# A change to a kernel

A Trainium2 kernel in raw Bass. Each change is traced through the code before it is run; then its result is given, and at the end why.

## The inputs

From the reference program:

~~~python
D_MODEL = 1024
BATCH = 1
SEQ = 1024
DEPTH = 1
DEC_BATCH = 1
DEC_SEQ = 64
PAST_LEN = 2048
CHUNK = 64
HEAD_DIM = 64
SWA_HEADS = 8
SWA_KV_HEADS = 2
SWA_GROUP = SWA_HEADS // SWA_KV_HEADS
WINDOW = 128
WIN_CHUNKS = WINDOW // CHUNK
BAND = (WIN_CHUNKS + 1) * CHUNK
FOX_HEADS = 8
FOX_BLOCK = 128
N_BUCKETS = 32
MAX_DISTANCE = 128
D_FF = -(-8 * D_MODEL // (3 * 256)) * 256
EPS = 1e-6
NEG = -1e30
SCALE = HEAD_DIM ** -0.5
FORGET_BIAS = 3.0
QA_W = SWA_HEADS * HEAD_DIM
KVA_W = SWA_KV_HEADS * HEAD_DIM
FOX_W = FOX_HEADS * HEAD_DIM
F_OFF = QA_W + 2 * KVA_W + 3 * FOX_W
N_IN = F_OFF + FOX_HEADS + 2 * D_MODEL
kernel_name = 'hybrid_swa_sink_fox_stream_step'
_drawn_inputs = setup_inputs
def setup_inputs(seed: int = 0) -> dict:
    key = jax.random.key(seed)
    ks = jax.random.split(key, 20)
    f32 = jnp.float32
    def nrm(k, shape, scale):
        return jax.random.normal(k, shape, f32) * scale
    x_prompt = nrm(ks[0], (BATCH, SEQ, D_MODEL), 1.0)
    x_sample = nrm(ks[1], (DEC_BATCH, DEC_SEQ, D_MODEL), 1.0)
    cache_swa_k = nrm(ks[2], (DEPTH, DEC_BATCH, WINDOW, SWA_KV_HEADS, HEAD_DIM), 1.0)
    cache_swa_v = nrm(ks[3], (DEPTH, DEC_BATCH, WINDOW, SWA_KV_HEADS, HEAD_DIM), 1.0)
    cache_fox_k = nrm(ks[4], (DEPTH, DEC_BATCH, PAST_LEN, FOX_HEADS, HEAD_DIM), 1.0)
    cache_fox_v = nrm(ks[5], (DEPTH, DEC_BATCH, PAST_LEN, FOX_HEADS, HEAD_DIM), 1.0)
    cache_fox_logf = jax.nn.log_sigmoid(FORGET_BIAS + nrm(ks[6], (DEPTH, DEC_BATCH, PAST_LEN, FOX_HEADS), 0.3))
    g_mix = 1.0 + nrm(ks[7], (DEPTH, D_MODEL), 0.02)
    w_in = nrm(ks[8], (DEPTH, D_MODEL, N_IN), D_MODEL ** -0.5)
    w_in = w_in.at[:, :, F_OFF:F_OFF + FOX_HEADS].multiply(0.1)
    b_in = nrm(ks[9], (DEPTH, N_IN), 0.02).at[:, F_OFF:F_OFF + FOX_HEADS].add(FORGET_BIAS)
    rel_bias = nrm(ks[10], (N_BUCKETS, SWA_HEADS), 0.1)
    sinks = nrm(ks[11], (DEPTH, SWA_HEADS), 0.5)
    w_oa = nrm(ks[12], (DEPTH, QA_W, D_MODEL), QA_W ** -0.5)
    w_ob = nrm(ks[13], (DEPTH, FOX_W, D_MODEL), FOX_W ** -0.5)
    w_out = nrm(ks[14], (DEPTH, D_MODEL, D_MODEL), D_MODEL ** -0.5)
    g_ffn = 1.0 + nrm(ks[15], (DEPTH, D_MODEL), 0.02)
    w_gu = nrm(ks[16], (DEPTH, D_MODEL, 2 * D_FF), D_MODEL ** -0.5)
    w_down = nrm(ks[17], (DEPTH, D_FF, D_MODEL), D_FF ** -0.5)
    g_final = 1.0 + nrm(ks[18], (D_MODEL,), 0.02)
    return {'x_prompt': x_prompt, 'x_sample': x_sample,
            'cache_swa_k': cache_swa_k, 'cache_swa_v': cache_swa_v,
            'cache_fox_k': cache_fox_k, 'cache_fox_v': cache_fox_v, 'cache_fox_logf': cache_fox_logf,
            'g_mix': g_mix, 'w_in': w_in, 'b_in': b_in, 'rel_bias': rel_bias, 'sinks': sinks,
            'w_oa': w_oa, 'w_ob': w_ob, 'w_out': w_out, 'g_ffn': g_ffn, 'w_gu': w_gu,
            'w_down': w_down, 'g_final': g_final}
def setup_inputs(seed=0):
    import zlib
    import numpy as np
    out = dict(_drawn_inputs(seed))
    spreads = {}
    factors = {'cache_fox_logf': 64.0,
     'g_mix': 2.847,
     'rel_bias': 8.0,
     'sinks': 64.0,
     'g_ffn': 3.899,
     'g_final': 8.402}
    for name, (base, spread) in spreads.items():
        noise = np.random.default_rng([zlib.crc32(name.encode()), seed]).standard_normal(out[name].shape)
        drawn = base * np.exp(spread * noise) if base else spread * noise
        out[name] = __import__('jax').numpy.asarray(drawn.astype(out[name].dtype))
    for name, factor in factors.items():
        out[name] = (out[name] * factor).astype(out[name].dtype)
    return out
~~~

## The kernel

This version passes the check below. Parts that the changes do not touch are left out, as marked.

~~~python
from contextlib import ExitStack
import concourse.bass as bass
from concourse import mybir
F32 = mybir.dt.float32
F32R = mybir.dt.float32r
ALU = mybir.AluOpType
ACT = mybir.ActivationFunctionType
AX_X = mybir.AxisListType.X
P = 128
D = 1024
KD = D // P
SEQ, DEC, PAST = 1024, 64, 2048
T = SEQ + DEC
NPT = SEQ // P
NT = NPT + 1
HD = 64
CHUNK, WINDOW = 64, 128
# ... lines 18 to 21 left out
LOWEST = -3e38
SCALE = HD ** -0.5
N_BUCKETS, MAX_DISTANCE = 32, 128
QA, KA, VA, QB, KB, VB = 0, 4, 5, 6, 10, 14
NZ = 18
# ... lines 27 to 31 left out
THIRDS = [(0, 384), (384, 768), (768, T)]
# ... lines 33 to 40 left out
def rows_of(t):
    return P if t < NPT else DEC
# ... lines 43 to 45 left out
        pieces = groups = 0
# ... lines 47 to 58 left out
        self.n_units, self.n_pieces, self.n_groups = len(units), pieces, groups
# ... lines 60 to 64 left out
def build_program(nc, x_prompt, x_sample, cache_swa_k, cache_swa_v, cache_fox_k, cache_fox_v, cache_fox_logf,
# ... lines 66 to 96 left out
    with ExitStack() as ctx:
        base = (nc.sbuf_base + 63) // 64 * 64
        cursor = [base]
        def place(name, shape, dt=F32, at=None):
            n = 4
            for s in shape[1:]:
                n *= s
            off = cursor[0] if at is None else at
            if at is None:
                cursor[0] += (n + 31) // 32 * 32
            return nc.alloc_sbuf_tensor_at(name, shape, dt, offset=off)
        ident = place("ident", [P, P])
# ... lines 109 to 114 left out
        sink_cur = place("sink_cur", [P, 4])
# ... lines 116 to 134 left out
        zT = place("zT", [P, NZ, T])
        R0 = cursor[0]
        assert R0 + 102400 <= nc.sbuf_usable_end, (R0, nc.sbuf_usable_end)
        h_hi = place("h_hi", [P, KD, T], F32R, at=R0)
        h_lo = place("h_lo", [P, KD, T], F32R, at=R0 + 34816)
        xa = place("xa", [P, 2, D], at=R0 + 69632)
        xn = place("xn", [P, 2, D], at=R0 + 77824)
# ... lines 142 to 149 left out
        neglf = place("neglf", [8, T + PAST], at=R0 + 69632)
        bias_rev = place("bias_rev", [P, 8, 256], at=Z0 + 16 * ROW)
        sprob = place("sprob", [P, 2, SP], at=R0)
        o_tok = place("o_tok", [P, 2, P], at=R0 + 8448)
        negc_p = place("negc_p", [P, 2, SEQ], at=R0 + 9472)
# ... lines 155 to 164 stand in the diff
        kc_raw = place("kc_raw", [P, PAST // P, P], at=R0 + 26112)
        vc = place("vc", [P, PAST // P, P], at=R0 + 34304)
        k_stack = place("k_stack", [P, 2, SEQ], F32R, at=R0 + 42496)
        q_hi = place("q_hi", [P, 2, SEQ], F32R, at=R0 + 50688)
        q_lo = place("q_lo", [P, 2, SEQ], F32R, at=R0 + 58880)
# ... lines 170 to 178 left out
        sel = place("sel", [P, 2, P], at=R0 + 98816)
# ... lines 180 to 202 left out
        ps = ctx.enter_context(nc.psum_tensor("ps", [P, 8, 512], F32))
        sems = {}
        def sem(name):
            if name not in sems:
                sems[name] = ctx.enter_context(nc.semaphore(name))
            return sems[name]
        w_landed = [sem("w_landed0"), sem("w_landed1")]
        w_hi_done, w_lo_done, w_used = sem("w_hi_done"), sem("w_lo_done"), sem("w_used")
# ... lines 211 to 218 left out
        swa_units = []
        for g in range(2):
# ... lines 221 to 227 stand in the diff
                    else:
# ... lines 229 to 240 stand in the diff
                W = P * (t + 1)
                rows, tile = slice(0, P), slice(P * t, P * t + P)
                products = []
                for c in range(0, W, 512):
                    w = min(512, W - c)
                    keys = k_stack[:, e, c:c + w]
                    products.append((rows, c, w, q_hi[:, e, tile], keys, True, False))
                    products.append((rows, c, w, q_lo[:, e, tile], keys, False, c + w < W))
                products.append((rows, P * t, P, ident_r[:, :], causal_r[:, :], False, True))
                fox_units.append(dict(rows=P, v=[vb_tok[:, j, 64 * e:64 * e + 64] for j in range(t + 1)], e=e, t=t, g=0,
                                      both=False, per_bank=4, first=LOWEST,
                                      pieces=[dict(w=W, add=negc_p[:, e, 0:W], products=products)]))
        pieces = []
        for c, w in ((0, 1024), (1024, 512), (1536, 512), (PAST, DEC)):
            products = []
            for b in range(0, w, 512):
                for e in range(2):
                    keys = ks_stack[:, e, c + b:c + b + min(512, w)]
                    rows = slice(0, P)
# ... lines 260 to 264 left out
        fox_units.append(dict(rows=P, v=[vc[:, j, :] for j in range(PAST // P)] + [vk_tok[:, 0, :]], e=0, t=NPT, g=0,
                              both=True, per_bank=3, first=LOWEST, pieces=pieces))
# ... lines 267 to 272 left out
        STAGE_SAMPLE = [g[0] for g in stage].index("sample")
        def highs(n):
# ... lines 275 to 280 stand in the diff
            return sprob[0:u["rows"], u["n"] % 2, :]
        def turned_at(u):
            return 0 if u["both"] else (u["n"] % 2) * T
        def empty_groups(eng, copy, who, plan, tag, it, u):
            n, R, nb = u["n"], u["rows"], u["blocks"]
            mine = [g for g in range(u["group0"], u["group1"]) if plan.emptied(g)[0] == who]
            if mine and n >= 2:
                eng.wait_ge(sem(f"{tag}_o_ready"), it * plan.n_units + (n if u["both"] else n - 1))
# ... lines 289 to 303 left out
        def _(sp):
            def hold():
                sp.sem_inc(sem("sp_hold"), 1)
# ... lines 307 to 321 left out
            def load_x(t):
                if t >= 2:
                    sp.wait_ge(sem("a_xn_ready"), t - 1)
                src = xp[t] if t < NPT else xs_d
# ... lines 326 to 336 left out
            sp.wait_ge(sem("a_lo_ready"), 2 * NT)
# ... lines 338 to 352 left out
                    sp.wait_ge(sem("x_negc_saved"), 16)
# ... lines 354 to 434 left out
        def _(pool):
# ... lines 436 to 466 left out
            pool.wait_ge(sem("negc_ready"), 2)
            pool.dma_start(negc_d, neglf[:, :]).then_inc(sem("x_negc_saved"), 16)
            pool.wait_ge(sem("x_negc_saved"), 16)
# ... lines 470 to 480 left out
            with pool.Fori(0, 4) as it:
# ... lines 482 to 491 left out
                pool.dma_start(pk_fox[:, :, bass.ds(P * it, P)], kb_tok[:, :, :]).then_inc(sem("kv_stored"), 16)
                pool.dma_start(sk_fox[:, bass.ds(P * it, P)], vk_tok[:, 1, :]).then_inc(sem("kv_stored"), 16)
                pool.dma_start(pv_fox[:, :, bass.ds(P * it, P)], vb_tok[:, :, :]).then_inc(sem("kv_stored"), 16)
                pool.dma_start(sv_fox[:, bass.ds(P * it, P)], vk_tok[:, 0, :]).then_inc(sem("kv_stored"), 16)
            for g, (t0, nt, _, _, _) in enumerate(GROUPS):
                for t in range(nt):
                    pool.wait_ge(sem(f"y_ready{g}"), t + 1)
                    dst = yp[t0 + t] if t0 + t < NPT else ys
                    pool.dma_start(dst, yn[0:rows_of(t0 + t), t % 2, :]).then_inc(sem(f"y_stored{g}{t % 2}"), 16)
        @block.scalar
        def _(a):
            def split_hi(n, slot):
                m = (n - slot) // 2 if isinstance(n, int) else None
                a.wait_ge(w_landed[slot], 32 * (m + 1) if m is not None else 16 * (n - slot) + 32)
                if not isinstance(n, int) or n >= 2:
                    a.wait_ge(w_used, n - 1)
                nc.scalar.copy(w_hi[:, slot, :], w_raw[:, slot, :]).then_inc(w_hi_done, 1)
# ... lines 509 to 512 left out
                a.wait_ge(sem(f"{tag}_recip"), t + 1)
                nc.scalar.activation(stat[0:R, t % 8, 3:4], stat[0:R, t % 8, 2:3], ACT.Sqrt).then_inc(sem(f"{tag}_rstd"), 1)
            def norm_hi(dst, R, tag, t, c0):
# ... lines 516 to 522 stand in the diff
                a.wait_ge(sem(f"xa_landed{t % 2}"), 16 * (t // 2 + 1))
                if t >= 2:
                    a.wait_ge(sem("a_turned"), 2 * (t - 1))
                norm_square(xa[0:R, t % 2, :], xn[0:R, t % 2, :], R, "a", t)
            square_a(0)
            for t in range(NT):
# ... lines 529 to 537 stand in the diff
            nc.scalar.activation(expo[:, :], negabs[:, :], ACT.Exp).then_inc(sem("lf_exp"), 1)
            a.wait_ge(sem("lf_step"), 5)
            nc.scalar.activation(logp[:, :], onep[:, :], ACT.Ln).then_inc(sem("lf_ln"), 1)
            def z_evac(n, slot):
                a.wait_ge(w_used, n + 1)
                for s, (c0, c1) in enumerate(THIRDS):
                    nc.scalar.activation(zT[:, bass.ds(n, 1), c0:c1] if not isinstance(n, int) else zT[:, n, c0:c1],
                                         ps[:, 3 * slot + s, 0:c1 - c0], ACT.Identity,
# ... lines 546 to 557 left out
            def attention(plan, tag, it, sink, between=None):
                U = plan.units
                def exp(u):
                    n, R, W = u["n"], u["rows"], u["width"]
                    a.wait_ge(sem(f"{tag}_m_ready"), it * plan.n_units + n + 1)
# ... lines 563 to 566 left out
                    nc.scalar.activation(probs, probs, ACT.Exp,
                                         bias=negm[0:R, n % 4:n % 4 + 1], accum_out=rowsum[0:R, n % 4:n % 4 + 1]) \
                        .then_inc(sem(f"{tag}_p_ready"), 1)
                exp(U[0])
                for u in U[:plan.n_steps]:
                    if u["n"] + 1 < plan.n_steps:
                        exp(U[u["n"] + 1])
                    empty_groups(a, nc.scalar.copy, "act", plan, tag, it, u)
                    if between:
                        between(u["n"])
                if plan.tail:
# ... lines 578 to 586 stand in the diff
            nc.scalar.copy(causal_r[:, :], causal[:, :]).then_inc(sem("x_consts_act"), 1)
            for e in range(2):
                rows = slice(64 * e, 64 * e + 64)
                nc.scalar.copy(causal_s[rows, :], causal[rows, rows]).then_inc(sem("x_consts_act"), 1)
            for q in (qs_hi, qs_lo):
                for e in range(2):
                    nc.scalar.mul(q[:, e, :], ident[:, :], 0.0).then_inc(sem("x_consts_act"), 1)
            def stage_hi(it, n):
# ... lines 595 to 600 left out
                elif kind == "cache":
                    for e in range(2):
                        rows = slice(64 * e, 64 * e + 64)
                        ins = nc.scalar.copy(ks_stack[rows, e, 512 * x:512 * x + 512], ps[rows, bank, :])
                else:
                    for e in range(2):
                        nc.scalar.mul(qs_hi[:, e, DEC * e:DEC * e + DEC], ps[:, bank, DEC * e:DEC * e + DEC], SCALE)
                        rows = slice(64 * e, 64 * e + 64)
                        ins = nc.scalar.copy(ks_stack[rows, e, PAST:PAST + DEC], zT[rows, bass.ds(KB + it, 1), SEQ:T])
                ins.then_inc(sem("x_hi"), 1)
            with a.Fori(0, 4) as it:
                for e in range(2):
                    rows = slice(64 * e, 64 * e + 64)
# ... lines 614 to 618 left out
            for g, (t0, nt, tok0, ntok, slices) in enumerate(GROUPS):
# ... lines 620 to 663 left out
                def square_d(t):
                    R = rows_of(t0 + t)
                    a.wait_ge(sem(f"{tag}_x1"), nt + t + 1)
# ... lines 667 to 671 left out
                        a.wait_ge(sem(f"y_stored0{parity}"), 16 * ((GROUPS[0][1] + 1 - parity) // 2))
                square_d(0)
                for t in range(nt):
# ... lines 675 to 681 stand in the diff
                    if not first:
                        a.wait_ge(sem(f"e{g}_act"), len(slices) * (f - 1))
                    for s, (c0, c1) in enumerate(slices):
                        nc.scalar.activation(silu[:, par, c0:c1], ps[:, 4 * par + s, 0:c1 - c0], ACT.Silu) \
# ... lines 686 to 691 left out
                def act_hi(m, kt, par, first):
                    if not first:
                        a.wait_ge(w_used, b + OFF_F + m - 1)
                    src = act[:, bass.ds(kt, 2), 0:ntok] if not isinstance(kt, int) else act[:, kt:kt + 2, 0:ntok]
                    nc.scalar.copy(as_hi[:, par, :, 0:ntok], src).then_inc(sem(f"f{g}_ahi"), 1)
                a.wait_ge(sem(f"e{g}_act"), len(slices) * NFF)
                act_hi(0, 0, 0, True)
                for half in range(2):
                    n0 = b + OFF_F + 11 * half
                    last = g == 1 and half == 1
# ... lines 702 to 726 left out
        def _(v):
# ... lines 728 to 731 left out
            def norm_recip(R, tag, t):
                s = stat[0:R, t % 8, :]
                v.wait_ge(sem(f"{tag}_square"), t + 1)
                nc.vector.tensor_scalar(s[:, 1:2], s[:, 0:1], 1.0 / D, EPS, ALU.mult, ALU.add).then_inc(sem(f"{tag}_mean"), 1)
                v.wait_ge(sem(f"{tag}_mean"), t + 1)
                nc.vector.reciprocal(s[:, 2:3], s[:, 1:2]).then_inc(sem(f"{tag}_recip"), 1)
            def norm_scale(dst, x_ap, g_row, R, tag, t):
                v.wait_ge(sem(f"{tag}_rstd"), t + 1)
                nc.vector.scalar_tensor_tensor(out=dst, in0=x_ap, scalar=stat[0:R, t % 8, 3:4], in1=g_row[0:R, :],
                                               op0=ALU.mult, op1=ALU.mult).then_inc(sem(f"{tag}_xn_ready" if tag[0] != "y" else f"y_ready{tag[1]}"), 1)
            def norm_lo(dst_lo, dst_hi, R, tag, t, c0):
# ... lines 743 to 749 stand in the diff
            nc.vector.memset(logit[:, :], 0.0).then_inc(sem("dve_fill"), 1)
            norm_recip(P, "a", 0)
            v.wait_ge(gmix_landed, 16)
            for t in range(NT):
                R = rows_of(t)
# ... lines 755 to 763 stand in the diff
            v.wait_ge(sem("wf_split"), 1)
            nc.vector.tensor_tensor(wf_lo[:, :, :], wf_raw[:, :, :], wf_hi[:, :, :].bitcast(F32), ALU.subtract) \
# ... lines 766 to 770 left out
            nc.vector.tensor_tensor(lg[:, 0:NPT, :], ps[:, 6, 0:NPT * 8].rearrange("p (t h) -> p t h", h=8),
                                    bf_rows[:, :].unsqueeze(1).broadcast_to([P, NPT, 8]), ALU.add).then_inc(sem("lf_step"), 1)
# ... lines 773 to 775 left out
            nc.vector.scalar_tensor_tensor(out=negabs[:, :], in0=logit[:, :], scalar=-1.0, in1=logit[:, :],
                                           op0=ALU.mult, op1=ALU.min).then_inc(sem("lf_step"), 2)
            v.wait_ge(sem("lf_exp"), 1)
            nc.vector.tensor_scalar(onep[:, :], expo[:, :], 1.0, None, ALU.add).then_inc(sem("lf_step"), 1)
            v.wait_ge(sem("lf_step"), 5)
            nc.vector.scalar_tensor_tensor(out=expo[:, :], in0=onep[:, :], scalar=1.0, in1=expo[:, :],
                                           op0=ALU.subtract, op1=ALU.subtract).then_inc(sem("lf_step"), 1)
            v.wait_ge(sem("lf_step"), 6)
            v.wait_ge(sem("lf_ln"), 1)
            nc.vector.tensor_tensor(logp[:, :], logp[:, :], expo[:, :], ALU.subtract).then_inc(sem("lf_step"), 1)
# ... lines 786 to 801 left out
            for c0, c1 in ((0, SEQ), (SEQ, SEQ + PAST + DEC)):
                nc.vector.tensor_tensor_scan(neglf[:, c0:c1], one[0:8, :].broadcast_to([8, c1 - c0]), neglf[:, c0:c1],
                                             0.0, ALU.mult, ALU.add).then_inc(sem("scan"), 1)
            v.wait_ge(sem("scan"), 2)
            nc.vector.tensor_copy(rinv[0:8, 0:1], neglf[:, SEQ + PAST + DEC - 1:]).then_inc(sem("negc_ready"), 1)
            v.wait_ge(sem("negc_ready"), 1)
            nc.vector.tensor_scalar(neglf[:, SEQ:], neglf[:, SEQ:], rinv[0:8, 0:1], None, ALU.subtract) \
                .then_inc(sem("negc_ready"), 1)
# ... lines 810 to 814 left out
            nc.vector.memset(bias[0:CHUNK, :, WINDOW + CHUNK:256], NEG).then_inc(sem("bias_evac"), 1)
            nc.vector.memset(bias[CHUNK:P, :, 0:CHUNK], NEG).then_inc(sem("bias_evac"), 1)
            with v.Fori(1, NZ // 2) as i:
                split_lo(2 * i + 1, 1)
                split_lo(2 * i + 2, 0)
            v.wait_ge(sem("z_evac"), 3 * NZ)
# ... lines 821 to 831 stand in the diff
                    .then_inc(sem("s_prep_evac"), 1)
            v.wait_ge(sem("s_prep_pe"), 3)
# ... lines 834 to 845 stand in the diff
            def attention(plan, tag, it, sink, dst_block, between=None):
                U = plan.units
                self_n = [0]
                n_self = plan.n_units * (2 if sink else 1)
# ... lines 850 to 853 left out
                def scores(u):
                    n, R = u["n"], u["rows"]
                    if n >= 2:
                        v.wait_ge(sem(f"{tag}_pt_ready"), it * plan.n_groups + U[n - 1 if u["both"] else n - 2]["group1"])
                    col = 0
                    for c, piece in enumerate(u["pieces"]):
# ... lines 860 to 862 left out
                        src = ps[0:R, 2 * (pc % 2):2 * (pc % 2) + 2, :].rearrange("p b c -> p (b c)")
                        nc.vector.tensor_tensor_reduce(
                            out=score_room(u)[:, col:col + w], in0=src[:, 0:w], in1=piece["add"],
                            scale=1.0, scalar=u["first"], op0=ALU.add, op1=ALU.max,
# ... lines 867 to 869 left out
                    nc.vector.tensor_reduce(negm[0:R, n % 4:n % 4 + 1], maxpart[0:R, n % 4, 0:len(u["pieces"])], AX_X,
                                            ALU.max, negate=True).then_inc(sem(f"{tag}_m_ready"), 1)
# ... lines 872 to 882 stand in the diff
                            ins = nc.vector.tensor_scalar(o_tok[rows, tl, 0:HD], ps[rows, 6, HD * h:HD * h + HD], rinv[rows, c],
                                                          None, ALU.mult)
                    else:
                        ins = nc.vector.tensor_scalar(o_tok[0:R, tl, 64 * e:64 * e + 64], ps[0:R, 6, 0:HD], rinv[0:R, c], None,
                                                      ALU.mult)
                    ins.then_inc(sem(f"{tag}_o_evac"), 1)
                def turn_back(u):
# ... lines 890 to 892 left out
                    if u["both"]:
                        for h in range(2):
                            rows = slice(64 * h, 64 * h + 64)
# ... lines 896 to 917 left out
                if plan.tail:
                    empty_groups(v, nc.vector.tensor_copy, "dve", plan, tag, it, U[-1])
# ... lines 920 to 945 stand in the diff
                    v.wait_ge(sem("x_stage_pe"), it * N_STAGE + n + 1)
                    ins = nc.vector.tensor_copy(x[:, 4 * c:4 * c + 4, :], ps[:, bank, :].rearrange("p (t c) -> p t c", t=4))
                else:
                    v.wait_ge(sem("x_hi"), it * highs(N_STAGE) + highs(n + 1))
                    if kind == "q":
                        ins = scaled_rest(q_lo[:, x, 512 * c:512 * c + 512], ps[:, bank, :], q_hi[:, x, 512 * c:512 * c + 512])
# ... lines 952 to 975 left out
            for g, (t0, nt, tok0, ntok, slices) in enumerate(GROUPS):
# ... lines 977 to 1020 left out
                def residual(half, done, name):
                    v.wait_ge(w_used, done)
                    for t in range(nt):
                        R = rows_of(t0 + t)
                        part = x1[0:R, t, 512 * half:512 * half + 512]
                        nc.vector.tensor_tensor(part, ps[0:R, (half * nt + t) % 6, :], part, ALU.add).then_inc(sem(name), 1)
# ... lines 1027 to 1030 left out
                v.wait_ge(sem(f"x1_landed{g}"), 16 * nt)
# ... lines 1032 to 1034 left out
                residual(1, b + OFF_D + 8, f"d{g}_x1")
                tag = f"d{g}"
                norm_recip(rows_of(t0), tag, 0)
                v.wait_ge(sem("grow_landed"), 32)
                for t in range(nt):
                    R = rows_of(t0 + t)
# ... lines 1041 to 1047 stand in the diff
                    for s, (c0, c1) in enumerate(slices):
                        dst = act[:, bass.ds(f, 1), c0:c1]
                        nc.vector.tensor_tensor(dst, ps[:, 4 * par + 2 + s, 0:c1 - c0], silu[:, par, c0:c1], ALU.mult) \
# ... lines 1051 to 1065 left out
                def act_lo(m, kt, par):
                    v.wait_ge(sem(f"f{g}_ahi"), m + 1)
                    nc.vector.tensor_tensor(as_lo[:, par, :, 0:ntok], act[:, bass.ds(kt, 2), 0:ntok],
                                            as_hi[:, par, :, 0:ntok].bitcast(F32), ALU.subtract).then_inc(sem(f"f{g}_alo"), 1)
# ... lines 1070 to 1094 left out
        def _(pe):
# ... lines 1096 to 1099 left out
            def t_block(slot, kts, bank0, slices, x_hi, x_lo, ready=None):
                hi, lo = v8(w_hi, slot), v8(w_lo, slot)
                for s, (c0, c1) in enumerate(slices):
                    if ready is not None:
                        ready(s)
                    for k in kts:
                        last = split_product(ps[:, bank0 + s, 0:c1 - c0], hi[:, k, :], lo[:, k, :], x_hi[:, k, c0:c1],
                                             x_lo[:, k, c0:c1], k == kts[0], k == kts[-1])
                return last
# ... lines 1109 to 1127 stand in the diff
                R = rows_of(t)
                for k in range(KD):
                    last = split_product(ps[0:R, 6, 8 * t:8 * t + 8], h_hi[:, k, P * t:P * t + R], h_lo[:, k, P * t:P * t + R],
                                         wf_hi[:, k, :], wf_lo[:, k, :], k == 0, k == KD - 1)
            last.then_inc(sem("f_pe"), 1)
            def z_block(n, slot):
# ... lines 1134 to 1138 left out
                t_block(slot, range(KD), 3 * slot, THIRDS, h_hi, h_lo).then_inc(w_used, 1)
# ... lines 1140 to 1145 left out
            for n, tiles in enumerate(groups):
                if n >= 2:
                    pe.wait_ge(sem("turn_lf_dve"), n - 1)
                for j, src in enumerate(tiles):
                    R = src.shape[0]
                    last = nc.tensor.transpose(ps[0:8, 6 + n % 2, P * j:P * j + R], src, ident[0:R, 0:R])
# ... lines 1152 to 1163 left out
            for q in range(2):
                for j in range(4):
                    t = 4 * q + j
                    last = nc.tensor.transpose(ps[:, 4 + q, P * j:P * j + P], zT[:, VA, P * t:P * t + P], ident[:, :])
                last.then_inc(sem("s_prep_pe"), 1)
# ... lines 1169 to 1171 left out
            nc.tensor.transpose(ps[:, 6, 2 * P:3 * P], zT[:, KA, SEQ - P:SEQ], ident[:, :]).then_inc(sem("s_prep_pe"), 1)
            pe.wait_ge(sem("swa_cache_landed"), 32)
            nc.tensor.transpose(ps[:, 7, 0:P], ck_sb[:, :], ident[:, :]).then_inc(sem("s_prep_pe"), 1)
            def hold():
                pe.sem_inc(sem("pe_hold"), 1)
            def attention(plan, tag, it, between=None):
                U = plan.units
                def scores(u):
                    for c, piece in enumerate(u["pieces"]):
# ... lines 1181 to 1184 left out
                        for rows, col, w, lhsT, rhs, start, stop in piece["products"]:
                            last = nc.tensor.matmul(ps[rows, 2 * (pc % 2) + col // 512, col % 512:col % 512 + w], lhsT, rhs,
                                                    start=start, stop=stop)
                        last.then_inc(sem(f"{tag}_s_ready"), 1)
                def turn(u):
                    n, R, nb = u["n"], u["rows"], u["blocks"]
                    pe.wait_ge(sem(f"{tag}_p_ready"), it * plan.n_units + n + 1)
                    for g in range(u["group0"], u["group1"]):
# ... lines 1193 to 1197 left out
                        for blk in range(b0, min(b0 + u["per_bank"], nb)):
                            K = u["v"][blk].shape[0]
                            last = nc.tensor.transpose(ps[0:K, 4 + g % 2, (blk - b0) * R:(blk - b0) * R + R],
                                                       score_room(u)[:, P * blk:P * blk + K], ident[0:R, 0:R])
                        last.then_inc(sem(f"{tag}_pt_ready"), 1)
                def outputs(u):
# ... lines 1204 to 1213 left out
                    for blk, val in enumerate(u["v"]):
                        K = val.shape[0]
                        p0 = turned_at(u) + blk * R
                        last = nc.tensor.matmul(ps[0:R, 6, 0:w], probT[0:K, p0:p0 + R], val,
# ... lines 1218 to 1220 left out
                    R, tl = u["rows"], u["tile"]
# ... lines 1222 to 1248 left out
                turn_outputs(u)
                if plan.tail:
# ... lines 1251 to 1259 stand in the diff
            def stage_pe(it, n):
                kind, x, c, bank = stage[n]
# ... lines 1262 to 1275 left out
                if kind == "q":
                    last = nc.tensor.matmul(ps[:, bank, :], sel[:, x, :], zT[:, bass.ds(QB + it, 1), 512 * c:512 * c + 512],
                                            start=True, stop=True)
                elif kind == "tok":
                    for j in range(4):
                        last = nc.tensor.transpose(ps[:, bank, P * j:P * j + P], cur[:, c, P * j:P * j + P], ident[:, :])
                elif kind == "cache":
                    for j in range(4):
                        last = nc.tensor.transpose(ps[:, bank, P * j:P * j + P], kc_raw[:, 4 * x + j, :], ident[:, :])
                else:
# ... lines 1286 to 1288 left out
                    for j in range(2):
                        last = nc.tensor.transpose(ps[0:DEC, bank, P + P * j:2 * P + P * j], cur_s[:, j, :], ident[:, :])
# ... lines 1291 to 1302 left out
            for g, (t0, nt, tok0, ntok, slices) in enumerate(GROUPS):
# ... lines 1304 to 1310 left out
                def c_block(j, n, slot, first):
# ... lines 1312 to 1326 left out
                    t_block(slot, range(4, 8), 6, slices, ab_hi, ab_lo).then_inc(w_used, 1)
# ... lines 1328 to 1332 left out
                def token_products(slot, half, first, last_k, l_hi, l_lo, k_of):
                    hi, lo = v2(w_hi, slot), v2(w_lo, slot)
                    for q in range(2):
                        for t in range(nt):
# ... lines 1337 to 1339 left out
                            last = split_product(ps[0:R, (half * nt + t) % 6, :], lh, ll, hi[:, q, :], lo[:, q, :],
                                                 first and q == 0, last_k and q == 1)
                    return last
                pe.wait_ge(sem(f"c{g}_lo"), KD)
                for half in range(2):
                    for c in range(4):
                        n = b + OFF_D + 4 * half + c
                        pe.wait_ge(w_lo_done, n + 1)
                        if half == 1 and c == 0 and 2 * nt > 6:
# ... lines 1349 to 1354 stand in the diff
                def e_block(f, n, par, first):
                    pe.wait_ge(w_lo_done, n + 1)
                    if not first:
                        pe.wait_ge(sem(f"e{g}_act"), ns * (f - 1))
                    t_block(0, range(KD), 4 * par, slices, h2_hi, h2_lo).then_inc(w_used, 1)
                    pe.wait_ge(w_lo_done, n + 2)
                    t_block(1, range(KD), 4 * par + 2, slices, h2_hi, h2_lo).then_inc(w_used, 1)
# ... lines 1362 to 1367 left out
                for half in range(2):
                    n0 = b + OFF_F + 11 * half
                    def f_chunk(n, m, slot, first, last_k):
                        pe.wait_ge(w_lo_done, n + 1)
                        pe.wait_ge(sem(f"f{g}_alo"), m + 1)
                        token_products(slot, half, first, last_k, lambda k: as_hi[:, slot, k, :], lambda k: as_lo[:, slot, k, :], 0) \
                            .then_inc(w_used, 1)
                    if half == 1 and 2 * nt > 6:
                        pe.wait_ge(sem(f"f{g}_evac"), 2 * nt - 6)
# ... lines 1377 to 1411 left out
~~~

## The check

Each version is built for the chip and then run in the instruction-level simulator with its race detector on. The run must end, and the outputs must be finite and agree with the reference within bounds. A version can fail by a data race, a semaphore race, a deadlock, NaN or inf, wrong values, a read of memory that it has not written, or a refusal by the build. The simulator fills memory that was never written with NaN and refuses most reads of bytes that still belong to an earlier tile. The race detector takes semaphore waits and drains, with what follows from them, as order. Queue order serves between TensorE's matmuls and transposes, except in the row-tile case below; on another engine it does not order a compute instruction's write after an earlier compute instruction's read, whatever the distance. It also counts as data races, when nothing orders them, two engines on one PSUM bank and 32-partition quadrant, reads included; two matmuls from different row tiles of one tiling mode into one bank and quadrant; and two Pool instructions in which different Q7 cores both read or both write the same 16 partitions, the cores being counted from each operand's start partition. A wait on an engine's compute instruction covers its earlier compute instructions. Most reads of SBUF or PSUM bytes last written under another tensor's name are refused, padding included.

## Change 1, to the kernel above

~~~diff
--- before.py
+++ after.py
@@ -155,10 +155,12 @@
         negc_s = place("negc_s", [P, PAST + DEC], at=R0 + 17664)
         probT = place("probT", [P, 2 * T], at=Z0 + KA * ROW)
         bias_cur = place("bias_cur", [P, 4, 256], at=R0 + 26112)
-        qa_cur = place("qa_cur", [P, 2, T], at=R0 + 51200)
-        ka_dup = place("ka_dup", [P, 2, T + WINDOW], at=R0 + 67584)
+        qa_hi = place("qa_hi", [P, 4, T], F32R, at=R0 + 30208)
+        qa_lo = place("qa_lo", [P, 4, T], F32R, at=R0 + 47616)
+        sel_a = place("sel_a", [P, 2, P], at=R0 + 65024)
+        ka_stack = place("ka_stack", [P, 2, T + WINDOW], F32R, at=R0 + 67584)
         va_tok = place("va_tok", [P, NT + 1, P], at=R0 + 77312)
-        ka_cur = place("ka_cur", [P, T + WINDOW], at=R0 + 82432)
+        ka_cur = place("ka_cur", [P, T + WINDOW], F32R, at=R0 + 82432)
         va_cur = place("va_cur", [P, NT + 1, HD], at=R0 + 87296)
         ka_out = place("ka_out", [P, 2, P], at=R0 + 89856 + 0)
         ck_sb = place("ck_sb", [P, P], at=R0 + 90880)
@@ -221,7 +223,6 @@
             for t in range(NT):
                 for e in range(2):
                     R = rows_of(t)
-                    lo, hi = 64 * e, 64 * e + 64
                     if t < NPT:
                         a, b, c0 = (P * (t - 1), P * (t + 1), 0) if t else (0, P, P)
                         v = [va_cur[:, j, :] for j in range(max(t - 1, 0), t + 1)]
@@ -229,12 +230,12 @@
                         a, b, c0 = SEQ, T + WINDOW, 0
                         v = [va_cur[:, NPT, :], va_cur[0:DEC, NPT + 1, :]]
                     w = b - a
+                    tile, head = slice(P * t, P * t + R), 2 * g + e
                     swa_units.append(dict(
-                        rows=R, v=v, e=e, t=t, g=g, both=False, per_bank=4,
-                        first=sink_cur[0:R, 2 * g + e:2 * g + e + 1],
-                        pieces=[dict(w=w, add=bias_cur[0:R, 2 * g + e, c0:c0 + w],
-                                     products=[(slice(0, R), 0, w, qa_cur[lo:hi, g, P * t:P * t + R], ka_cur[lo:hi, a:b],
-                                                True, True)])]))
+                        rows=R, v=v, e=e, t=t, g=g, both=False, per_bank=4, first=sink_cur[0:R, head:head + 1],
+                        pieces=[dict(w=w, add=bias_cur[0:R, head, c0:c0 + w],
+                                     products=[(slice(0, R), 0, w, qa_hi[:, head, tile], ka_cur[:, a:b], True, False),
+                                               (slice(0, R), 0, w, qa_lo[:, head, tile], ka_cur[:, a:b], False, True)])]))
         fox_units = []
         for t in range(NPT):
             for e in range(2):
@@ -275,6 +276,8 @@
             return sum(g[0] != "tok" for g in stage[:n])
         def pieces_before(it, plan, u):
             return it * plan.n_pieces + u["piece1"]
+        def norm_bank(t, q):
+            return 6 - 2 * (t % 2) + q
         def score_room(u):
             if u["both"]:
                 return sprob[:, :, :].rearrange("p b c -> p (b c)")
@@ -516,7 +519,7 @@
                 for q in range(2):
                     a.wait_ge(sem(f"{tag}_turned"), 2 * t + q + 1)
                     nc.scalar.copy(dst[:, 4 * q:4 * q + 4, c0:c0 + R],
-                                   ps[:, 6 + q, :].rearrange("p (k c) -> p k c", k=4)[:, :, 0:R]) \
+                                   ps[:, norm_bank(t, q), :].rearrange("p (k c) -> p k c", k=4)[:, :, 0:R]) \
                         .then_inc(sem(f"{tag}_hi"), 1)
             def square_a(t):
                 R = rows_of(t)
@@ -529,9 +532,11 @@
                 norm_sqrt(rows_of(t), "a", t)
                 if t + 1 < NT:
                     square_a(t + 1)
-                norm_hi(h_hi, rows_of(t), "a", t, P * t)
-                if t == 1:
+                if t >= 1:
+                    norm_hi(h_hi, rows_of(t - 1), "a", t - 1, P * (t - 1))
+                if t == 2:
                     split_hi(0, 0)
+            norm_hi(h_hi, rows_of(NT - 1), "a", NT - 1, P * (NT - 1))
             a.wait_ge(small_landed, 16 * 8)
             nc.scalar.copy(wf_hi[:, :, :], wf_raw[:, :, :]).then_inc(sem("wf_split"), 1)
             a.wait_ge(sem("lf_step"), 4)
@@ -578,9 +583,20 @@
                     exp(U[-1])
                     empty_groups(a, nc.scalar.copy, "act", plan, tag, it, U[-1])
             a.wait_ge(sem("h_saved"), 32)
+            a.wait_ge(w_used, NZ)
+            for kv in range(2):
+                rows = slice(64 * kv, 64 * kv + 64)
+                nc.scalar.copy(ka_stack[rows, kv, 0:SEQ], zT[rows, KA, 0:SEQ]).then_inc(sem("s_k_hi"), 1)
+                nc.scalar.copy(ka_stack[rows, kv, SEQ + WINDOW:], zT[rows, KA, SEQ:T]).then_inc(sem("s_k_hi"), 1)
+            a.wait_ge(sem("s_prep_pe"), 4)
+            for kv in range(2):
+                rows = slice(64 * kv, 64 * kv + 64)
+                nc.scalar.copy(ka_stack[rows, kv, SEQ:SEQ + WINDOW], ps[rows, 7, 0:P]).then_inc(sem("s_k_hi"), 1)
             with a.Fori(0, 2) as it:
-                for g in range(2):
-                    nc.scalar.mul(qa_cur[:, g, :], zT[:, bass.ds(2 * it + g, 1), :], SCALE).then_inc(sem("s_q_staged"), 1)
+                for m in range(4 * len(THIRDS)):
+                    head, (c0, c1) = m // len(THIRDS), THIRDS[m % len(THIRDS)]
+                    a.wait_ge(sem("s_q_pe"), it * 4 * len(THIRDS) + m + 1)
+                    nc.scalar.mul(qa_hi[:, head, c0:c1], ps[:, m % 4, 0:c1 - c0], SCALE).then_inc(sem("s_q_hi"), 1)
                 attention(SWA, "s", it, True)
             a.wait_ge(sem("s_ot_evac"), 2 * SWA.n_tiles)
             nc.scalar.copy(ident_r[:, :], ident[:, :]).then_inc(sem("x_consts_act"), 1)
@@ -675,7 +691,9 @@
                     norm_sqrt(rows_of(t0 + t), tag, t)
                     if t + 1 < nt:
                         square_d(t + 1)
-                    norm_hi(h2_hi, rows_of(t0 + t), tag, t, P * t)
+                    if t >= 1:
+                        norm_hi(h2_hi, rows_of(t0 + t - 1), tag, t - 1, P * (t - 1))
+                norm_hi(h2_hi, rows_of(t0 + nt - 1), tag, nt - 1, P * (nt - 1))
                 def e_block(f, n, par, first):
                     split_hi(n + 1, 1)
                     split_hi(n + 2, 0)
@@ -743,7 +761,7 @@
                 for q in range(2):
                     v.wait_ge(sem(f"{tag}_hi"), 2 * t + q + 1)
                     nc.vector.tensor_tensor(dst_lo[:, 4 * q:4 * q + 4, c0:c0 + R],
-                                            ps[:, 6 + q, :].rearrange("p (k c) -> p k c", k=4)[:, :, 0:R],
+                                            ps[:, norm_bank(t, q), :].rearrange("p (k c) -> p k c", k=4)[:, :, 0:R],
                                             dst_hi[:, 4 * q:4 * q + 4, c0:c0 + R].bitcast(F32), ALU.subtract) \
                         .then_inc(sem(f"{tag}_lo" if tag != "a" else "a_lo_ready"), 1)
             nc.vector.memset(one[:, :], 1.0).then_inc(sem("dve_fill"), 1)
@@ -755,9 +773,11 @@
                 norm_scale(xn[0:R, t % 2, :], xa[0:R, t % 2, :], gmix_row, R, "a", t)
                 if t + 1 < NT:
                     norm_recip(rows_of(t + 1), "a", t + 1)
-                norm_lo(h_lo, h_hi, R, "a", t, P * t)
-                if t == 1:
+                if t >= 1:
+                    norm_lo(h_lo, h_hi, rows_of(t - 1), "a", t - 1, P * (t - 1))
+                if t == 2:
                     split_lo(0, 0)
+            norm_lo(h_lo, h_hi, rows_of(NT - 1), "a", NT - 1, P * (NT - 1))
             v.wait_ge(sem("setup_pe"), 2)
             nc.vector.tensor_copy(relrow[:, :], ps[0:8, 0, 0:REL]).then_inc(sem("relrow_ready"), 1)
             nc.vector.tensor_copy(bin_cols[:, :], ps[:, 1, 0:34]).then_inc(sem("bin_ready"), 1)
@@ -821,11 +841,23 @@
             v.wait_ge(sem("h_saved"), 32)
             v.wait_ge(w_used, NZ)
             v.wait_ge(sem("x_negc_saved"), 16)
+            def scaled_rest(out, x, hi):
+                return nc.vector.scalar_tensor_tensor(out=out, in0=x, scalar=SCALE, in1=hi.bitcast(F32), op0=ALU.mult,
+                                                      op1=ALU.subtract)
+            def stack_lo(stack, src, e, c0, c1, src_cols):
+                hi, lo = slice(64 * e, 64 * e + 64), slice(64 - 64 * e, 128 - 64 * e)
+                return nc.vector.tensor_tensor(stack[lo, e, c0:c1], src(hi, src_cols), stack[hi, e, c0:c1].bitcast(F32),
+                                               ALU.subtract)
+            def select_heads(sel, name):
+                for e in range(2):
+                    nc.vector.tensor_copy(sel[:, e, :].rearrange("p (a c) -> p a c", a=2),
+                                          ident[:, 64 * e:64 * e + 64].unsqueeze(1).broadcast_to([P, 2, 64])) \
+                        .then_inc(sem(name), 1)
+            select_heads(sel_a, "s_sel")
             for kv in range(2):
-                for half in range(2):
-                    src = zT[64 * kv:64 * kv + 64, KA, :]
-                    nc.vector.tensor_copy(ka_dup[64 * half:64 * half + 64, kv, 0:SEQ], src[:, 0:SEQ]).then_inc(sem("dup"), 1)
-                    nc.vector.tensor_copy(ka_dup[64 * half:64 * half + 64, kv, SEQ + WINDOW:], src[:, SEQ:T]).then_inc(sem("dup"), 1)
+                for n, (c0, c1, src) in enumerate(((0, SEQ, slice(0, SEQ)), (SEQ + WINDOW, T + WINDOW, slice(SEQ, T)))):
+                    v.wait_ge(sem("s_k_hi"), 2 * kv + n + 1)
+                    stack_lo(ka_stack, lambda r, cc: zT[r, KA, cc], kv, c0, c1, src).then_inc(sem("s_k_lo"), 1)
             for q in range(2):
                 v.wait_ge(sem("s_prep_pe"), q + 1)
                 nc.vector.tensor_copy(va_tok[:, 4 * q:4 * q + 4, :], ps[:, 4 + q, :].rearrange("p (t c) -> p t c", t=4)) \
@@ -834,12 +866,10 @@
             nc.vector.tensor_copy(va_tok[0:DEC, NPT + 1, :], ps[0:DEC, 6, 0:P])
             nc.vector.tensor_copy(ka_out[0:DEC, 1, :], ps[0:DEC, 6, P:2 * P])
             nc.vector.tensor_copy(ka_out[:, 0, :], ps[:, 6, 2 * P:3 * P]).then_inc(sem("s_prep_evac"), 1)
-            v.wait_ge(sem("s_prep_pe"), 4)
             for kv in range(2):
-                for half in range(2):
-                    nc.vector.tensor_copy(ka_dup[64 * half:64 * half + 64, kv, SEQ:SEQ + WINDOW],
-                                          ps[64 * kv:64 * kv + 64, 7, 0:P]).then_inc(sem("dup"), 1)
-            v.wait_ge(sem("dup"), 12)
+                v.wait_ge(sem("s_k_hi"), 5 + kv)
+                stack_lo(ka_stack, lambda r, cc: ps[r, 7, cc], kv, SEQ, SEQ + WINDOW, slice(0, P)).then_inc(sem("s_k_lo"), 1)
+            v.wait_ge(sem("s_k_lo"), 6)
             v.wait_ge(sem("swa_cache_landed"), 32)
             v.wait_ge(sem("s_prep_evac"), 3)
             v.wait_ge(sem("bias_evac"), 6)
@@ -872,11 +902,12 @@
                 def normalise(u):
                     n, R, e = u["n"], u["rows"], u["e"]
                     c = slice(n % 4, n % 4 + 1)
-                    v.wait_ge(sem(f"{tag}_o_ready"), it * plan.n_units + n + 1)
+                    v.wait_ge(sem(f"{tag}_p_ready"), it * plan.n_units + n + 1)
                     if sink:
                         chained(nc.vector.tensor_tensor(rowsum[0:R, c], rowsum[0:R, c], sinkexp[0:R, c], ALU.add))
                     chained(nc.vector.reciprocal(rinv[0:R, c], rowsum[0:R, c]))
                     tl = u["tile"] % 2
+                    v.wait_ge(sem(f"{tag}_o_ready"), it * plan.n_units + n + 1)
                     if u["both"]:
                         for h in range(2):
                             rows = slice(64 * h, 64 * h + 64)
@@ -920,26 +951,20 @@
                     normalise(U[-1])
                     turn_back(U[-1])
             with v.Fori(0, 2) as it:
-                nc.vector.tensor_copy(ka_cur[:, :], ka_dup[:, bass.ds(it, 1), :]).then_inc(sem("s_staged"), 1)
+                nc.vector.tensor_copy(ka_cur[:, :], ka_stack[:, bass.ds(it, 1), :].bitcast(F32)).then_inc(sem("s_staged"), 1)
                 nc.vector.tensor_copy(va_cur[:, 0:NT, :], va_tok[:, 0:NT, bass.ds(HD * it, HD)]).then_inc(sem("s_staged"), 1)
                 nc.vector.tensor_copy(va_cur[0:DEC, NT, :], va_tok[0:DEC, NT, bass.ds(HD * it, HD)]).then_inc(sem("s_staged"), 1)
                 nc.vector.tensor_copy(bias_cur[:, :, :], bias[:, bass.ds(4 * it, 4), :]).then_inc(sem("s_staged"), 1)
                 nc.vector.tensor_copy(sink_cur[:, :], sink_rows[:, bass.ds(4 * it, 4)]).then_inc(sem("s_staged"), 1)
+                for m in range(4 * len(THIRDS)):
+                    head, (c0, c1) = m // len(THIRDS), THIRDS[m % len(THIRDS)]
+                    v.wait_ge(sem("s_q_hi"), it * 4 * len(THIRDS) + m + 1)
+                    scaled_rest(qa_lo[:, head, c0:c1], ps[:, m % 4, 0:c1 - c0], qa_hi[:, head, c0:c1]).then_inc(sem("s_q_lo"), 1)
                 v.wait_ge(sem("s_staged"), 5 * it + 5)
                 v.wait_ge(small_landed, 16 * 8)
                 attention(SWA, "s", it, True, lambda i, g: 2 * i + g)
             v.wait_ge(sem("kv_stored"), 16 * 8)
-            for e in range(2):
-                nc.vector.tensor_copy(sel[:, e, :].rearrange("p (a c) -> p a c", a=2),
-                                      ident[:, 64 * e:64 * e + 64].unsqueeze(1).broadcast_to([P, 2, 64])) \
-                    .then_inc(sem("x_consts_dve"), 1)
-            def scaled_rest(out, x, hi):
-                return nc.vector.scalar_tensor_tensor(out=out, in0=x, scalar=SCALE, in1=hi.bitcast(F32), op0=ALU.mult,
-                                                      op1=ALU.subtract)
-            def stack_lo(stack, src, e, c0, c1, src_cols):
-                hi, lo = slice(64 * e, 64 * e + 64), slice(64 - 64 * e, 128 - 64 * e)
-                return nc.vector.tensor_tensor(stack[lo, e, c0:c1], src(hi, src_cols), stack[hi, e, c0:c1].bitcast(F32),
-                                               ALU.subtract)
+            select_heads(sel, "x_consts_dve")
             def stage_lo(it, n):
                 kind, x, c, bank = stage[n]
                 if kind == "tok":
@@ -1041,7 +1066,9 @@
                     norm_scale(yn[0:R, t % 2, :], x1[0:R, t, :], gffn_row, R, tag, t)
                     if t + 1 < nt:
                         norm_recip(rows_of(t0 + t + 1), tag, t + 1)
-                    norm_lo(h2_lo, h2_hi, R, tag, t, P * t)
+                    if t >= 1:
+                        norm_lo(h2_lo, h2_hi, rows_of(t0 + t - 1), tag, t - 1, P * (t - 1))
+                norm_lo(h2_lo, h2_hi, rows_of(t0 + nt - 1), tag, nt - 1, P * (nt - 1))
                 def finish_ff(f, n, par):
                     v.wait_ge(w_used, n + 2)
                     v.wait_ge(sem(f"e{g}_silu"), ns * (f + 1))
@@ -1109,19 +1136,19 @@
             def turn_tile(src, R, t, tag):
                 pe.wait_ge(sem(f"{tag}_xn_ready"), t + 1)
                 for q in range(2):
-                    if t >= 1:
-                        pe.wait_ge(sem(f"{tag}_lo" if tag != "a" else "a_lo_ready"), 2 * (t - 1) + q + 1)
+                    if t >= 2:
+                        pe.wait_ge(sem(f"{tag}_lo" if tag != "a" else "a_lo_ready"), 2 * (t - 2) + q + 1)
                     for k in range(4):
-                        last = nc.tensor.transpose(ps[:, 6 + q, P * k:P * k + R], src[:, P * (4 * q + k):P * (4 * q + k) + P],
+                        last = nc.tensor.transpose(ps[:, norm_bank(t, q), P * k:P * k + R], src[:, P * (4 * q + k):P * (4 * q + k) + P],
                                                    ident[0:R, 0:R])
                     last.then_inc(sem(f"{tag}_turned"), 1)
             pe.wait_ge(consts_made, 3)
+            for t in range(NT):
+                turn_tile(xn[0:rows_of(t), t % 2, :], rows_of(t), t, "a")
             pe.wait_ge(small_landed, 16 * 8)
             nc.tensor.matmul(ps[0:8, 0, 0:REL], relb_sb[:, :], onehot_sb[:, :], start=True, stop=True) \
                 .then_inc(sem("setup_pe"), 1)
             nc.tensor.transpose(ps[:, 1, 0:34], bin_rows[:, :], ident[0:34, 0:34]).then_inc(sem("setup_pe"), 1)
-            for t in range(NT):
-                turn_tile(xn[0:rows_of(t), t % 2, :], rows_of(t), t, "a")
             pe.wait_ge(sem("a_lo_ready"), 2 * NT)
             pe.wait_ge(sem("wf_split"), 2)
             for t in range(NT):
@@ -1251,9 +1278,17 @@
                     turn(U[-1])
                     outputs(U[-1])
                     turn_outputs(U[-1])
+            pe.wait_ge(sem("s_sel"), 2)
             with pe.Fori(0, 2) as it:
+                for m in range(4 * len(THIRDS)):
+                    head, (c0, c1) = m // len(THIRDS), THIRDS[m % len(THIRDS)]
+                    if m >= 4:
+                        pe.wait_ge(sem("s_q_lo"), it * 4 * len(THIRDS) + m - 3)
+                        hold()
+                    nc.tensor.matmul(ps[:, m % 4, 0:c1 - c0], sel_a[:, head % 2, :], zT[:, bass.ds(2 * it + head // 2, 1), c0:c1],
+                                     start=True, stop=True).then_inc(sem("s_q_pe"), 1)
                 pe.wait_ge(sem("s_staged"), 5 * it + 5)
-                pe.wait_ge(sem("s_q_staged"), 2 * it + 2)
+                pe.wait_ge(sem("s_q_lo"), it * 4 * len(THIRDS) + 4 * len(THIRDS))
                 attention(SWA, "s", it)
             pe.wait_ge(sem("x_consts_act"), 8)
             pe.wait_ge(sem("x_consts_dve"), 2)
@@ -1349,6 +1384,7 @@
                             pe.wait_ge(sem(f"d{g}_x1"), 2 * nt - 6)
                         token_products(c % 2, half, c == 0, c == 3, lambda k: mg_hi[:, k, :], lambda k: mg_lo[:, k, :], 2 * c) \
                             .then_inc(w_used, 1)
+                pe.wait_ge(sem(f"d{g}_x1"), 2 * nt)
                 for t in range(nt):
                     turn_tile(yn[0:rows_of(t0 + t), t % 2, :], rows_of(t0 + t), t, f"d{g}")
                 pe.wait_ge(sem(f"d{g}_lo"), 2 * nt)
~~~

### Trace

1. Hunks in order.
- Layout: `qa_hi`, `qa_lo`, `sel_a`, `ka_stack` are new; `qa_cur`, `ka_dup` go; `ka_cur` becomes F32R.
- SWA units: two products, K=128.
- `norm_bank`: banks 6/7 for even t, 4/5 for odd; used in `norm_hi`, `norm_lo`, `turn_tile`.
- ACT and DVE norm loops: hi/lo lag one tile, in "a" and in d.
- ACT: `ka_stack` copies, `s_k_hi`; `qa_hi` from PSUM, `s_q_hi`.
- DVE: `select_heads`, `stack_lo`, `s_k_lo`, `qa_lo`, `s_q_lo`; `normalise` waits `p_ready` first.
- PE: setup products move after the turns; a select loop on banks 0-3; a new `d{g}_x1` wait.

2. Bytes from R0. `bias_cur` ends at 30208. `qa_hi` is 4·1088·4 = 17408, ending at 47616; `qa_lo` ends at 65024; `sel_a` ends at 66048. `ka_stack` is 2·1216·4 = 9728, 67584 to 77312. `va_tok` ends at 82432 and `ka_cur` at 87296. The new tiles do not overlap one another. They do lie over `h_hi`, `h_lo` (34816 to 69632) and `neglf`, which starts at 69632 and holds 3136·4 = 12544 bytes on partitions 0-7, to 82176.

3. Norm pipeline, first trips. Tile 0 uses banks 6/7 and tile 1 uses 4/5. Tile 2 waits `2 * (t - 2) + q + 1`, so `a_lo_ready` 1 then 2, meaning tile 0's DVE reads, which followed ACT's through `a_hi`. Can it lock? ACT at t=1 runs sqrt(1), then square_a(2) needing `a_turned` 2, then hi(0). DVE at t=1 runs scale(1), recip(2), lo(0). PE turns tile 0 without any lo. At t=3, square_a(4) needs `a_turned` 6, hence lo(0), issued at t=1. Tile 8 waits lo(6), issued at t=7. The epilogues finish tile 8, giving 18. No cycle.

4. Do banks 4/5 collide with others? In "a", PE waits `a_lo_ready` 2·NT before the f and z products, and setup uses banks 0 and 1. In d, residuals read banks 0-5 through `% 6`; the added `pe.wait_ge(sem(f"d{g}_x1"), 2 * nt)` closes that before the turns. The DVE residual needs only `w_used`, which PE has already posted, so this wait can be met.

5. Select loop. `sel_a[:, e]` repeats ident columns 64e to 64e+63 twice, so the output holds head e on both halves. Block `2 * it + head // 2` and parity `head % 2` agree with head = 2g+e. `ka_stack` holds hi keys on one half and the rest on the other, so K=128 gives q·(hi+lo), for `qa_hi` and then `qa_lo`. The values are right and SCALE is applied once. All columns are filled: 0:1024, 1024:1152 and 1152:1216, on both halves for both kv.

6. Banks and counts. m=0 to 3 write banks 0-3. m=4 waits `s_q_lo` 1, which is m=0's last reader; m=11 waits 8, which is m=7's. For it=1, m=4 waits 13. The first four writes at it=0 follow `s_sel`, posted by DVE after `z_evac` 3·NZ. At it=1 PE has already waited the last `s_p_ready`, which follows the DVE score reads. ACT's rewrite of `qa_hi` follows `s_q_pe`, posted after PE's it=0 reads.

7. Bank 7: ACT copies kv=1 from partitions 64-127 while DVE may read 0-63 after `s_k_hi` 5. The Trainium skill (PSUM) makes bank × quadrant the unit of conflict, so these are disjoint. `stack_lo` starts both inputs on one partition. PSUM appears once among the inputs, as the vector rule asks.

8. `probT` covers zT blocks KA and VA. DVE's earlier reads there are closed by `v.wait_ge(sem("s_k_lo"), 6)`. ACT's reads are closed through `s_k_hi`, DVE and `s_m_ready`. ACT reads zT KA after its own write: `a.wait_ge(w_used, NZ)` is there, and z banks alternate between two slots; the z_block waits are left out.

9. `normalise`: does the earlier reciprocal overwrite `rinv[n%4]` while unit n-4's scaling still reads it? DVE waited `o_ready` of n-1 in the previous step, and that PE output reuses bank 6 after earlier evacuations; the PE wait itself is left out. `rowsum` is final at `p_ready`.

10. `ka_stack` writes against older bytes. The engine's two gates are
`a.wait_ge(sem("h_saved"), 32)` and `a.wait_ge(w_used, NZ)`.
Then kv=0 writes `ka_stack[rows, kv, 0:SEQ]` on partitions 0-63, bytes 67584 to 71680. The part from 69632 to 71680 on partitions 0-7 is `neglf`. Its last reader is `pool.dma_start(negc_d, neglf[:, :]).then_inc(sem("x_negc_saved"), 16)`.

11. Is that DMA finished when ACT writes? DVE waits `v.wait_ge(sem("x_negc_saved"), 16)`, and before the change DVE was the writer of `ka_dup` at the same address. At this point ACT formerly wrote only `qa_cur`, 51200 to 59904, clear of `neglf`. ACT now writes first; DVE's `stack_lo` waits on ACT, not the reverse. `w_used` 18 follows DVE's split_lo, which follows the tensor_scalar that finished `neglf`. That orders the producer, not the DMA's read. By the Trainium skill (DMA), landing is known only from the full completion count.

12. Could another path carry it? SP has its own `x_negc_saved` wait in a nested block among left-out lines; were it ahead of a z weight load, `w_landed` would carry it into `w_used`. The printed lines do not show that. DVE names `x_negc_saved` separately after `w_used` NZ, which suggests `w_used` does not imply it. `h_saved` is a save of h and names nothing of `neglf`. `s_prep_pe` 4 comes only after the first four copies.

13. SP's fox loads into 30208 to 51200, formerly a gap, are left out and cannot be judged.

14. Weighing. Norm lag, select loop, arithmetic and PSUM reuse close. The open access is ACT's first `ka_stack` copy over `neglf` while the Pool-issued DMA may still read it, with no printed order. The forecast is a data race, with doubt left for an order through SP's unseen lines.

Verdict before the run: it fails with a data race (chance of passing: 36 in 100).

### Result

The version failed with a data race.

~~~text
RaceCondition: Single-core race (core 0)
WRITE(ka_stack_98) without proper synchronization with prior op READ(neglf_87) that updates x_negc_saved to 16, but this WRITE only waited on x_negc_saved >= 0. The prior op is SDMA packets on SWDGE queue 0 (qPoolDynamic) engines 0,1,2,3,4,5,6,7 (#21 on engine 0).
Prior Instruction I-940 :  PL DMACopy wait:S[negc_ready]>=2 out=[dt.float32@negc_d_set:[[3136, 8], [1, 3136]]] in=[dt.float32@neglf_87_set:[[3136, 8], [1, 3136]]] queue=qPoolDynamic mode=Copy oob_is_err=True cce_op=AluOpType.bypass single_packet=False ant_dge_precooked=False  update:S[x_negc_saved]+=16
Current Instruction I-1229 : ACT TensorCopy wait:S[w_used]>=18 out=[dt.float32r@ka_stack_98_set:[[2432, 64], [1, 1024]]] in=[dt.float32@zT_74_set+4352:[[19584, 64], [1, 1024]]]  update:S[s_k_hi]++1
~~~

## Trying a fix

Steps 10 and 11 found this fault: ACT's I-1229 writes `ka_stack` after `w_used` 18, with `x_negc_saved` >= 0, while Pool's DMA I-940 may still read `neglf`. ACT needs its own wait for `x_negc_saved` 16 before its first `ka_stack` copy.

~~~diff
--- before.py
+++ after.py
@@ -585,4 +585,5 @@
             a.wait_ge(sem("h_saved"), 32)
             a.wait_ge(w_used, NZ)
+            a.wait_ge(sem("x_negc_saved"), 16)
             for kv in range(2):
                 rows = slice(64 * kv, 64 * kv + 64)
~~~

The full count of 16 puts the whole `neglf` read before every `ka_stack` write on ACT. The DMA's own wait is for `negc_ready` 2, which DVE posts before it waits on ACT's `s_k_hi`, so no cycle arises there. No increment or byte is added. The remaining risk is a hidden second fault, above all left-out SP loads into bytes 30208 to 51200, where `vc` and `k_stack` now overlap `qa_hi` and `qa_lo`. Chance of passing: 77 in 100.

The patched version passed the check.

The run confirms the forecast: the added wait closes the race, and no second fault, deadlock included, shows in the check; the patched version was not run on a chip. It cures the fault and keeps the whole change. It gives up only the freedom of ACT's copies to start before the DMA completes. The worry about SP's loads between 30208 and 51200 rested on left-out lines; the check found nothing there. Another wait could serve: DVE posts `s_sel` after its own wait for `x_negc_saved` 16, so a wait for `s_sel` on ACT before its first `ka_stack` copy would carry the same order (not run).

## Why change 1 failed

The rule that decides the case comes from the Trainium skill's DMA page: only the full completion count of 16 tells that a DMA has finished. Before the change DVE filled `ka_dup` at this address, after its own wait for that count.

A chip is exposed too, because a late read would store key bytes in `negc_d`. The z loop lies in between, so the DMA has likely finished by then; no line guarantees it (not run).

The trace in hindsight. The forecast before the first run was right, and steps 10 and 11 decided it. The sums check: 12544, 82176, 9728 and 77312 all recount, as do the select-loop waits 1, 8 and 13. One reason in step 4 is too narrow: DVE also waits `v.wait_ge(sem(f"x1_landed{g}"), 16 * nt)` before `residual(1, b + OFF_D + 8, f"d{g}_x1")`, so the residuals do not need only `w_used`; the patched version's pass shows that the added `d{g}_x1` wait can still be met.

Step 12 rested on left-out SP lines and on a guess from DVE's separate wait; the message settles it, since ACT had no order after the DMA's read by any path. Steps 8, 9 and 13 also leaned on unseen lines. The patched version's pass shows that the checker finds no fault there.

To carry over. When a change moves the first write of a reused SBUF address to another engine, check that this engine itself waits for, or is otherwise ordered after, every earlier read and write of those bytes, a DMA's full completion count included.
